# A change to a kernel

A Trainium2 kernel in Tile. Each change is traced through the code before it is run; then its result is given, and at the end why.

## The inputs

From the reference program:

~~~python
D_MODEL = 1024
BATCH = 1
SEQ = 256
DEPTH = 2
GRID_W = 64
CTX_LEN = 256
N_BRANCH = 4
BRANCH_W = 512
GDN_HEADS = 4
GDN_DK = 128
GDN_DV = 128
GDN_CHUNK = 64
SHORT_CONV = 5
CONF_KW = 31
CONF_GROUPS = 4
FFT_GROUPS = 4
SGU_CHUNK = 128
SGU_GROUPS = 4
MOE_GROUPS = 4
MOE_PER_GROUP = 4
N_EXPERTS = MOE_GROUPS * MOE_PER_GROUP
MOE_TOPK = 2
EXPERT_HIDDEN = 512
DN_ALPHA = (2 * DEPTH) ** 0.25
DN_BETA = (8 * DEPTH) ** -0.25
LN_EPS = 1e-6
OFF_Q = 0
OFF_K = OFF_Q + GDN_HEADS * GDN_DK
OFF_V = OFF_K + GDN_HEADS * GDN_DK
OFF_Z = OFF_V + GDN_HEADS * GDN_DV
OFF_A = OFF_Z + GDN_HEADS * GDN_DV
OFF_B = OFF_A + 2 * GDN_HEADS
OFF_CONF = OFF_B + 2 * GDN_HEADS
OFF_FFT = OFF_CONF + 2 * BRANCH_W
OFF_SGU = OFF_FFT + BRANCH_W
OFF_GATE = OFF_SGU + 2 * BRANCH_W
N_IN = OFF_GATE + N_BRANCH * D_MODEL
kernel_name = 'hybrid_gdn_conformer_fnet_sgu_hmoe'
~~~

The reference program's inputs, by name, type and shape:

~~~text
x: float32 [1, 256, 1024]
c: float32 [1, 1024]
ctx: float32 [1, 256, 1024]
c_ctx: float32 [1024]
w_mod: float32 [2, 1024, 6144]
b_mod: float32 [2, 6144]
w_in: float32 [2, 1024, 8720]
b_in: float32 [2, 8720]
gdn_conv_w: float32 [2, 5, 1536]
gdn_a_log: float32 [2, 2, 4]
gdn_dt_bias: float32 [2, 2, 4]
gdn_norm_w: float32 [2, 128]
conf_dw_w: float32 [2, 31, 512]
conf_dw_b: float32 [2, 512]
conf_ln_g: float32 [2, 512]
conf_ln_b: float32 [2, 512]
sgu_ln_g: float32 [2, 512]
sgu_ln_b: float32 [2, 512]
sgu_ws: float32 [2, 4, 128, 128]
sgu_bs: float32 [2, 4, 128]
w_branch: float32 [2, 4, 512, 1024]
w_out: float32 [2, 1024, 1024]
b_out: float32 [2, 1024]
ln1_g: float32 [2, 1024]
ln1_b: float32 [2, 1024]
ln2_g: float32 [2, 1024]
ln2_b: float32 [2, 1024]
router_group_w: float32 [2, 1024, 4]
router_group_b: float32 [2, 4]
router_expert_w: float32 [2, 1024, 16]
router_expert_b: float32 [2, 16]
expert_w_gate: float32 [2, 16, 1024, 512]
expert_w_up: float32 [2, 16, 1024, 512]
expert_w_down: float32 [2, 16, 512, 1024]
~~~

## The kernel

This version passes the check below. Parts that the changes do not touch are left out, as marked.

~~~python
import itertools
import math
from contextlib import ExitStack
import numpy as np
import concourse.bass as bass
import concourse.tile as tile
from concourse import mybir
F32 = mybir.dt.float32
F32R = mybir.dt.float32r
BF16 = mybir.dt.bfloat16
I32 = mybir.dt.int32
AF = mybir.ActivationFunctionType
ALU = mybir.AluOpType
AX = mybir.AxisListType
P = 128
D = 1024
KD = 8
NL = 2
NE = 16
EH = 512
SEQ = 256
EPS = 1e-6
ALPHA = (2 * NL) ** 0.25
PAIRS = ((0, 3), (1, 2))
STEPS = ((0, 0), (1, 0), (1, 1), (0, 1))
O_Q, O_K, O_V, O_Z, O_AB, O_CONF, O_FFT, O_SGU, O_GATE, O_END = (
    0, 512, 1024, 1536, 2048, 2064, 3088, 3600, 4624, 8720)
PART = (("b_cm", 68), ("conv_w", 60), ("norm_w", 1), ("dw_w", 124), ("dw_b", 4), ("cln_g", 4), ("cln_b", 4),
        ("sln_g", 4), ("sln_b", 4), ("b_out", 8))
ROWS = (("dt", 8), ("alog", 8), ("b_ab", 16))
KINDS = ([int(c) for c in "11" "10110101101010"], [int(c) for c in "00" "10101010000000"])
def slot_ranks(kinds):
    heavy = 2
    light = heavy + sum(kinds[2:])
    r = [0, 1]
    for k in kinds[2:]:
        r.append(heavy if k else light)
        heavy, light = heavy + k, light + 1 - k
    return r
SLOT_RANK = [slot_ranks(k) for k in KINDS]
def offsets(spec):
    o, r = 0, {}
    for n, w in spec:
        r[n] = (o, w)
        o += w
    return r, o
PO, NP_ = offsets(PART)
RO, NR_ = offsets(ROWS)
CONST = (("mB", 192), ("A", 512), ("A16", 256), ("mB16", 32), ("nodiag", 64), ("I16", 16), ("bd", 4),
         ("half", 2), ("lvl", 128), ("pre", 256), ("first4", 4), ("key0", 16), ("hoff", 1))
CO, NC_ = offsets(CONST)
CONSTB = (("identb", 128), ("negE", 192), ("posI", 64), ("U", 128), ("meta", 36), ("iota", 128), ("cap", 32))
CB, NCB_ = offsets(CONSTB)
CONSTF = (("cs", 128), ("ct", 256), ("st", 256))
CF, NCF_ = offsets(CONSTF)
def pack(c, spec):
    return np.concatenate([np.asarray(c[n], np.float32).reshape(P, w) for n, w in spec], 1)
# ... lines 58 to 86 left out
    at = 2 * np.pi * ((t * p[None, None, :]) % SEQ) / SEQ
# ... lines 88 to 100 left out
def sincos():
    n, d, gw = SEQ, D, 64
    rows = n // gw
    row = np.broadcast_to(np.arange(rows, dtype=np.float32)[:, None], (rows, gw)).reshape(-1)
    col = np.broadcast_to(np.arange(gw, dtype=np.float32)[None, :], (rows, gw)).reshape(-1)
    q = d // 4
    omega = (np.float32(1.0) / (np.float32(10000.0) ** (np.arange(q, dtype=np.float32) / np.float32(q)))).astype(np.float32)
    def enc(pos):
        a = pos[:, None] * omega[None, :]
        return np.concatenate([np.sin(a), np.cos(a)], -1)
    return np.concatenate([enc(row), enc(col)], -1).astype(np.float32)
# ... lines 112 to 159 left out
class Build:
    RINGS = dict(w=("w", WB), wh=("wh", 4), wl=("wl", 4),
# ... lines 162 to 164 left out
    RINGS_G = dict(vo=("vo", 6), E1=("e1", 3), G1=("e1", 3), G16=("e1", 3), E16=("e1", 3),
                   **{n: ("d2", D2) for n in ("W", "R", "RT", "t1", "vn", "tmp", "o2", "KQ", "Rx", "Ux", "vns", "XU", "wsT", "sbs", "vln")},
                   attnT=("attnT", 2), ZT=("ZT", 2), ktok=("ktok", 2), S=("S", 1), qk=("qk", 1), cx=("cx", 1), RU=("RU", 1), RTU=("RTU", 1), ktmp=("ktmp", 1), k16=("k16", 1), kn16=("kn16", 1))
    RINGS_X = dict(xh=("xh", 1), xl=("xl", 1), merged=("merged", 1), yT=("merged", 1))
    RINGS_W = dict(w2=("w2", 6), xTh=("xT", 4), xTl=("xT", 4), rowt4=("xT", 4), hid=("hid", 2), hidT=("hidT", 2), rowt2=("hidT", 2), ix=("ix", 1), ixd=("ixd", 1), h=("h", 1),
# ... lines 170 to 172 left out
    def __init__(self, tc, a, out, dbg=None):
        self.tc, self.nc, self.a, self.out, self.dbg = tc, tc.nc, a, out, dbg
        self.n = 0
    def nm(self, s):
        self.n += 1
        return f"{s}_{self.n}"
    def sb(self, shape, tag, dtype=F32):
        pool = self.base
        for rings, pl in ((self.RINGS_G, self.poolG), (self.RINGS_X, self.poolX), (self.RINGS_W, self.poolW)):
            if tag in rings:
                pool = pl
                break
        else:
            rings = self.RINGS
        ring, bufs = rings.get(tag, (tag, 1))
        return pool.tile(list(shape), dtype, tag=ring, name=self.nm(tag), bufs=bufs)
    def ps(self, tag="mm"):
        return self.psum.tile([P, 512], F32, tag=tag, name=self.nm("ps" + tag), bufs=4)
    def dump(self, name, ap):
        if self.dbg is not None and name in self.dbg:
            self.nc.sync.dma_start(self.dbg[name], ap)
    def c(self, n):
        o, w = CO[n]
        return self.const[:, o:o + w]
    def cb(self, n):
        o, w = CB[n]
        return self.constb[:, o:o + w]
    def pp(self, n):
        o, w = PO[n]
        return self.part[:, o:o + w]
    def rr(self, n):
        o, w = RO[n]
        return self.rowt[:, o:o + w]
    def run(self):
        tc = self.tc
        with ExitStack() as ctx:
            self.base = ctx.enter_context(tc.tile_pool(name="sb", bufs=1))
            self.poolX = ctx.enter_context(tc.tile_pool(name="x", bufs=1))
            self.poolG = self.poolW = None
            self.psum = ctx.enter_context(tc.tile_pool(name="ps", bufs=4, space=bass.MemoryType.PSUM))
            self.setup()
            for l in range(NL):
                self.layer(l)
    def mm(self, out, lhsT, rhs, start, stop, **k):
        self.nc.tensor.matmul(out, lhsT, rhs, start=start, stop=stop, **k)
    def tr(self, out, in_, p=0):
        self.nc.tensor.transpose(out, in_, self.ident[p:p + in_.shape[0], p:p + in_.shape[0]])
    def tt(self, out, a, b, op=ALU.mult, eng=None):
        (eng or self.nc.vector).tensor_tensor(out, a, b, op)
    def act(self, out, in_, func=AF.Copy, **k):
        self.nc.scalar.activation(out, in_, func, **k)
# ... lines 224 to 245 left out
        self.xs = [[], []]
# ... lines 247 to 254 left out
    def late(self, dst, src):
        self.tc.keep_in_program_order(self.nc.sync.dma_start(dst, src))
    def setup2(self):
        nc = self.nc
        self.late(self.const, self.a["const"])
        self.hbg = self.sb([P, NL, 36], "hbg")
        self.late(self.hbg, self.a["bg"])
        nc.vector.tensor_scalar(self.hbg, self.hbg, 0.5, None, op0=ALU.mult)
        cbf = self.sb([P, NCB_], "xm")
        self.late(cbf, self.a["constb"])
        nc.vector.tensor_copy(self.constb, cbf)
        self.idr = self.sb([4, 4], "idr", F32R)
        self.act(self.idr, self.ident[0:4, 0:4])
    def wload(self, src):
        t = self.sb([P, D], "w")
        self.nc.sync.dma_start(t, src)
        return t
    def split(self, w, pool=False):
        hs = []
        for q in range(2):
            hi, lo = self.sb([P, 512], "wh", F32R), self.sb([P, 512], "wl", F32R)
            self.act(hi, w[:, 512 * q:512 * q + 512])
            self.tt(lo, w[:, 512 * q:512 * q + 512], hi.bitcast(F32), ALU.subtract, eng=self.nc.gpsimd if pool else None)
            hs.append((hi, lo))
        return hs
    def mm3(self, out, sh, sl, mh, ml, first, last):
        self.mm(out, sh, mh, first, False)
        self.mm(out, sh, ml, False, False)
        self.mm(out, sl, mh, False, last)
    def proj(self, l, c, nt, tag="mm"):
        hs = self.split(self.early.pop((l, c), None) or self.wload(self.a["wch"][l, c]))
        pt = self.ps(tag)
        for k in range(KD):
            hi, lo = hs[k // 4]
            s = slice(128 * (k % 4), 128 * (k % 4) + 128)
            self.mm3(pt[:, :nt], hi[:, s], lo[:, s], self.xh[:, k, :nt], self.xl[:, k, :nt], k == 0, k == KD - 1)
        return pt[:, :nt]
    def bias(self, i):
        o = PO["b_cm"][0] + i
        return self.part[:, o:o + 1]
# ... lines 295 to 319 left out
    def mod_tile(self, l, b, hf, k, ring):
        t = self.sb([P, D], ring)
        self.nc.sync.dma_start(t, self.a["wmod"][l, b, hf, k])
        return t
    def mod_group(self, pt, t, g, k):
        m = g % 2
        self.mm(pt[32 * g:32 * g + 32, :], self.silc[:, k, :], t[:, 512 * m:512 * m + 512],
                k == 0, k == KD - 1, tile_position=(0, 32 * g), skip_group_check=True)
    def mod_mm(self, pt, l, b, hf, k, ring):
        t = self.mod_tile(l, b, hf, k, ring)
        for m in range(2):
            self.mod_group(pt, t, 2 * hf + m, k)
# ... lines 332 to 344 left out
        pt = self.ps()
        for cb in range(4):
# ... lines 347 to 356 left out
    def pump(self, n):
        for _ in range(n):
            next(self.bg, None)
    def rsq(self, x, src, scale, bias, eng):
        eng.tensor_scalar(x, src, scale, bias, op0=ALU.mult, op1=ALU.add)
        self.tt(x, x, self.mhalf.to_broadcast(list(x.shape)), ALU.pow, eng=self.nc.gpsimd)
    def norm_stats(self, src, tag):
        nc = self.nc
        st = self.sb([P, 2, 6], tag + "bst")
        ag = self.sb([P, 2], tag + "bag")
        rs = self.sb([P, 1], tag + "brs")
        nc.vector.bn_stats(st[:, 0], src[:, 0:512])
        nc.vector.bn_stats(st[:, 1], src[:, 512:1024])
        nc.vector.bn_aggr(ag, st)
        self.act(rs, ag[:, 1:2], AF.Sqrt, bias=self.eps, scale=1.0)
        nc.vector.reciprocal(rs, rs)
        return ag[:, 0:1], rs
    def norm_rows(self, dst, src, tag=""):
        mu, rs = self.norm_stats(src, tag)
        self.nc.vector.tensor_scalar(dst, src, mu, rs, op0=ALU.subtract, op1=ALU.mult)
    def norm_act(self, dst, src, tag):
        mu, rs = self.norm_stats(src, tag)
        nm = self.sb([P, 1], tag + "nm")
        self.nc.vector.scalar_tensor_tensor(nm, mu, -1.0, rs, op0=ALU.mult, op1=ALU.mult)
        self.act(dst, src, AF.Identity, bias=nm, scale=rs)
    def norm_affine(self, dst, x, g, b, tag, tmp=None):
        mu, rs = self.norm_stats(x, tag)
        t = x if tmp is None else tmp
        self.nc.vector.scalar_tensor_tensor(t, x, mu, g, op0=ALU.subtract, op1=ALU.mult)
        self.nc.vector.scalar_tensor_tensor(dst, t, rs, b, op0=ALU.mult, op1=ALU.add)
    def load_h(self, l, tt, dst, eng=None):
        nc = self.nc
        src = self.hs if l else self.a["h0"]
        nc.gpsimd.dma_start(dst, src[128 * tt:128 * tt + 128, :])
        if l == 0 and tt < 2:
            t = self.sb([P, D], "xm")
            nc.gpsimd.dma_start(t, self.a["pos"][128 * tt:128 * tt + 128, :])
            self.tt(dst, dst, t, ALU.add, eng=eng)
    def mod_start(self):
        self.xh = self.sb([P, KD, 512], "xh", F32R)
        self.xl = self.sb([P, KD, 512], "xl", F32R)
    def mod_in(self, l, s, xs, ks=range(4)):
        nc = self.nc
        for k2 in ks:
            pt = self.ps("mm" if k2 % 2 else "g")
# ... lines 402 to 415 left out
    def mod1(self):
        self.mod_start()
        for k2 in range(4):
            for s in (1, 0):
                self.mod_in(0, s, self.xs[s], (k2,))
    def hilo(self, dst, src, act_src=None):
        self.act(dst[:, 0], src)
        self.tt(dst[:, 1], src, dst[:, 0].bitcast(F32), ALU.subtract)
# ... lines 424 to 426 left out
        for grp, hd in items:
# ... lines 428 to 464 left out
    def qkv_rest(self, l):
        self.qk = self.sb([P, 4, 2, 4, 2, 64], "qk")
        self.vtok = [self.sb([P, 512], "vo") for _ in range(4)]
        order = (1, 2) if l == NL - 1 else (1, 0, 2)
        self.qkv(l, [(g, h) for g in order for h in range(4)])
        for _ in self.npend:
            pass
    def v_out(self, hd, sv):
        pt = self.ps("g")
        svf = sv.rearrange("p s c i -> p (s c i)")
        for tt in range(4):
            self.tr(pt[:, 128 * tt:128 * tt + 128], svf[:, 128 * tt:128 * tt + 128])
        for tt in range(4):
            self.act(self.vtok[tt][:, 128 * hd:128 * hd + 128], pt[:, 128 * tt:128 * tt + 128])
    def qk_norm(self, grp, raws, nseg):
        nc = self.nc
        nt = 256 * nseg
        T = nt // 128
        pt = self.ps("g")
        for hd in range(4):
# ... lines 485 to 490 left out
        pt = self.ps("g")
        for tt in range(T):
# ... lines 493 to 496 left out
        pt = self.ps("g")
        for tt in range(T):
# ... lines 499 to 502 left out
        for hd in range(4):
# ... lines 504 to 513 left out
    def ab_load(self, l):
        w = self.sb([P, KD * 16], "wab")
        self.nc.gpsimd.dma_start(w, self.a["wab"][l].rearrange("p k n -> p (k n)"))
        self.wr = self.sb([P, 2, KD * 16], "wabr", F32R)
        self.hilo(self.wr, w)
    def ab(self, l):
        nc = self.nc
        wr = self.wr
        pt = self.ps()
# ... lines 523 to 527 left out
        pt = self.ps("g")
        for tt in range(4):
# ... lines 530 to 558 left out
        for dst, src in ((self.g, g), (self.beta, b)):
# ... lines 560 to 565 left out
        A = self.c("A").rearrange("p (k n) -> p k n", k=4)
# ... lines 567 to 590 left out
    def kkmat(self, tp, kq):
        pk = self.ps("g")
        seg, pr = tp // 2, tp % 2
        for hd in range(4):
            for hf in range(2):
                ch = self.qk[:, hd, seg, 2 * pr + hf]
                self.mm(pk[64 * hf:64 * hf + 64, 128 * hd:128 * hd + 64 * kq], ch[:, 0, :],
                        ch[:, 0:kq, :].rearrange("p k i -> p (k i)"), True, True, tile_position=(0, 64 * hf))
        return pk.rearrange("p (h k i) -> p h k i", h=4, k=2)
    def gdn_base(self):
        nc = self.nc
        U = self.sb([P, 16, 32], "Ux")
# ... lines 603 to 630 left out
        Q = self.sb([P, 512], "Ux")
        nc.vector.transpose(Q, U.rearrange("p c i -> p (c i)"))
        Qv = Q.rearrange("p (c g r) -> p g c r", c=16, g=2)
        R = self.sb([P, 512], "Ux")
# ... lines 635 to 643 left out
        RT = self.sb([P, 512], "Ux")
# ... lines 645 to 650 left out
    def gdn_pair(self, tp, need_o, home=None):
# ... lines 652 to 657 left out
        A = self.c("A").rearrange("p (k i) -> p k i", k=4)
# ... lines 659 to 664 left out
        XU = self.sb([P, 512], "XU")
# ... lines 666 to 668 left out
        for k in range(nk):
            G = self.sb([P, 4, 64], "G1")
# ... lines 671 to 676 left out
            E = self.sb([P, 4, 64], "E1")
# ... lines 678 to 683 left out
        R, RT = self.sb([P, 512], "Rx"), self.sb([P, 512], "Rx")
        for dst, src in ((R, self.RU), (RT, self.RTU)):
# ... lines 686 to 689 left out
        blocks = [(hf, x) for x in range(8) for hf in range(2)]
        def blockmm(pt, f, first):
            for hf, x in blocks:
                s, c = slice(64 * hf, 64 * hf + 64), slice(64 * x, 64 * x + 64)
                a, b = f(x)
                self.mm(pt[s, c], a[s, c], b[s, c], first, True, skip_group_check=True, tile_position=(64 * hf, 64 * hf))
        for s in range(2):
# ... lines 697 to 699 left out
            W = self.sb([P, 512], "W")
            self.tt(W.rearrange("p (x i) -> p x i", x=8), pt.rearrange("p (x i) -> p x i", x=8), lvl[:, s, None, :].to_broadcast([P, 8, 64]))
            if s == 0:
# ... lines 703 to 709 left out
                R, RT = Rn, RTn
            else:
                p2 = self.ps("g")
                blockmm(p2, lambda x: (W, RT) if x < 4 else (RT, W), True)
                ZT = place(1, "ZT")
# ... lines 715 to 717 left out
        for hd in range(4):
# ... lines 719 to 724 left out
    def gdn_scan(self, seg, prs, S, need_o, need_s):
        nc = self.nc
        for s in range(4):
            pr, hfF = STEPS[s]
            R = prs[pr]
# ... lines 730 to 763 left out
            if upd:
# ... lines 765 to 773 left out
                if first:
                    S = self.sb([P, 2, 4, 128], "S")
# ... lines 776 to 808 left out
    def gdn(self, l, last):
        self.gdn_base()
        self.op = {}
        S = None
        for seg in (1, 0):
# ... lines 814 to 819 left out
            S = self.gdn_scan(seg, prs, S, need_o, seg == 1)
            self.dump(f"S{l}", S)
    def rms_z(self, l, nt):
        nc = self.nc
        T = nt // 128
# ... lines 825 to 835 left out
        for hd in range(4):
# ... lines 837 to 890 left out
    def conf_step(self, nt, n):
        for c in self.conf_conv(n):
            self.posts.append(self.conf_post(nt, c))
        self.posts = [g for g in self.posts if next(g, 0) is None]
    def conf_post(self, nt, c):
# ... lines 896 to 900 left out
        T = nt // 128
        p2 = self.ps()
        for tt in range(T):
# ... lines 904 to 907 left out
        for tt in range(T):
# ... lines 909 to 913 left out
        for tt in range(T):
# ... lines 915 to 917 left out
        for tt in range(T):
# ... lines 919 to 921 left out
    def conf_br(self, l, nt):
        while self.taps or self.posts:
            self.conf_step(nt, len(self.taps))
        br = []
        for c in range(4):
            b = self.sb([P, 2, 512], "br", F32R)
            self.hilo(b[:, :, :nt], self.cx[:, c, :nt])
            br.append(b)
        return br
    def fourier(self, l, nt):
# ... lines 932 to 936 left out
        S = nt // 256
        def project(c):
            pt = self.proj(l, 24 + c, nt)
            x = self.sb([P, 512], "ca")[:, :nt]
            self.act(x, pt, AF.Identity, bias=self.bias(24 + c), scale=1.0)
            return x
        def channels(x):
            As = []
            for s in range(S):
# ... lines 946 to 948 left out
                A = self.sb([P, 2, 2, 128], "fA")
# ... lines 950 to 984 left out
    def sgu(self, l, nt):
        nc = self.nc
        T = nt // 128
# ... lines 988 to 997 left out
        def gelu(i):
            pt = self.proj(l, 28 + i, nt)
            v = self.sb([P, 512], "ca")[:, :nt]
            self.act(v, pt, AF.Gelu_apprx_tanh, bias=self.bias(28 + i), scale=1.0)
            return v
# ... lines 1003 to 1034 left out
        return br
    def merge(self, l, i, br, nt, first):
        nc = self.nc
        for dt in range(8):
# ... lines 1039 to 1056 left out
            if i != 1:
                self.pump(1)
    def row(self, l, kind, i, r, tag="rowt4"):
        t = self.sb([P, D], tag)
        src = self.a["big"][l, i] if kind == "big" else self.mods[l][r, D * i:D * i + D]
        self.nc.gpsimd.dma_start(t, src.partition_broadcast(P))
        return t
    def mix_out(self, l, ntt):
# ... lines 1065 to 1071 left out
        for tt in range(ntt):
            self.load_h(l, tt, self.h[:, tt], nc.gpsimd)
        mh = self.sb([P, KD, 512], "xh", F32R)
# ... lines 1075 to 1086 left out
        def wout(s):
            c = slice(256 * s, 256 * s + 256)
            for dt in range(KD):
                hs = self.split(self.wload(self.a["wout"][l, dt]), pool=s == 0 and ns == 2)
                pt = self.ps()[:, :256]
                for k in range(KD):
                    wh, wl = hs[k // 4]
                    q = slice(128 * (k % 4), 128 * (k % 4) + 128)
                    self.mm3(pt, wh[:, q], wl[:, q], mh[:, k, c], ml[:, k, c], k == 0, k == KD - 1)
                self.act(yT[:, dt, c], pt, AF.Identity, scale=s1[:, dt, s:s + 1], bias=s2[:, dt, s:s + 1])
# ... lines 1097 to 1112 left out
        def logits(tt, x):
            hT = self.sb([P, KD, P], "h2Tt")
            for q in range(2):
                pt = self.ps()
                for k in range(4):
                    self.tr(pt[:, 128 * k:128 * k + 128], x[:, 512 * q + 128 * k:512 * q + 128 * k + 128])
                self.act(hT[:, 4 * q:4 * q + 4, :].rearrange("p k t -> p (k t)"), pt)
            for k in range(KD):
                self.mm(plog[:, 20 * tt:20 * tt + 20], hT[:, k, :], rw[:, k, :], k == 0, k == KD - 1)
        xs = {}
        for s in reversed(range(ns)):
            wout(s)
            for tt in (2 * s, 2 * s + 1):
                xs[tt] = norms(tt)
        for tt in range(2, ntt):
            logits(tt, xs[tt])
        self.pump(1)
        logits(0, xs[0])
        logits(1, xs[1])
        self.pump(3)
        self.plog = plog
        self.dump(f"h1_{l}", self.h[:, :ntt])
    def route(self, l, ntt):
        nc = self.nc
        T = ntt
        v = nc.vector
        lg = self.sb([P, 4, 20], "lg")
        v.tensor_tensor(lg[:, :T], self.plog[:, :20 * T].rearrange("p (t n) -> p t n", t=T), self.rb[:, None, :].to_broadcast([P, T, 20]), ALU.add)
        gl = lg[:, :T, 0:4]
        s4 = lambda n: self.sb([P, 4, 4], n)[:, :T]
        s1 = lambda n: self.sb([P, 4], n)[:, :T]
        b4 = lambda ap: ap[:, :, None].to_broadcast([P, T, 4])
        f4 = self.c("first4")[:, None, :].to_broadcast([P, T, 4])
        def onehot(x, mx, tag):
            o, m = s4(tag), s1(tag + "m")
            v.tensor_tensor(o, x, b4(mx), ALU.is_equal)
            v.tensor_tensor(o, o, f4, ALU.mult)
            v.tensor_reduce(m, o, AX.X, ALU.max)
            v.tensor_tensor(o, o, b4(m), ALU.is_equal)
            return o
        gmx = s1("gmx")
        v.tensor_reduce(gmx, gl, AX.X, ALU.max)
        ohg = onehot(gl, gmx, "ohg")
        tmp = self.sb([P, 4, 16], "rt3")[:, :T]
        v.tensor_tensor(tmp.rearrange("p t (g j) -> p t g j", g=4), lg[:, :T, 4:20].rearrange("p t (g j) -> p t g j", g=4),
                        ohg[:, :, :, None].to_broadcast([P, T, 4, 4]), ALU.mult)
        es = s4("es")
        v.tensor_reduce(es, tmp.rearrange("p t (g j) -> p t j g", g=4), AX.X, ALU.add)
        v1, v2 = s1("v1"), s1("v2")
        v.tensor_reduce(v1, es, AX.X, ALU.max)
        oh1 = onehot(es, v1, "oh1")
        v.scalar_tensor_tensor(es, oh1, -1e30, es, op0=ALU.mult, op1=ALU.add)
        v.tensor_reduce(v2, es, AX.X, ALU.max)
        oh2 = onehot(es, v2, "oh2")
        o12 = s4("o12")
        v.tensor_tensor(o12, oh1, oh2, ALU.add)
        sel = self.sb([P, 4, 16], "selb", BF16)[:, :T]
        v.tensor_tensor(sel.rearrange("p t (g j) -> p t g j", g=4), ohg[:, :, :, None].to_broadcast([P, T, 4, 4]),
                        o12[:, :, None, :].to_broadcast([P, T, 4, 4]), ALU.mult)
        pc = self.ps()
        for tt in range(T):
            for u in range(tt + 1):
                self.mm(pc[:, 16 * tt:16 * tt + 16], self.cb("U") if u == tt else self.onesb, sel[:, u, :], u == 0, u == tt)
        for u in range(T):
            self.mm(pc[:, 64:80], self.onesb, sel[:, u, :], u == 0, u == T - 1)
        posm1 = self.sb([P, 4, 16], "posp")
        v.scalar_tensor_tensor(posm1[:, :T], pc[:, :16 * T].rearrange("p (t e) -> p t e", t=T), 1.0, sel, op0=ALU.add, op1=ALU.mult)
        posm = self.sb([P, 4, 2], "posm")
        v.tensor_scalar(posm[:, :T], posm1[:, :T, 0:2], -1.0, None, op0=ALU.add)
        self.ix, self.m3 = self.sb([P, 16, 2], "ix", I32), self.sb([P, 16, 3], "m3")
        stat = self.stat = self.cb("meta").rearrange("p (t c) -> p t c", t=4)
        self.slots([posm[:, :T, e] for e in range(2)], [stat] * 2, T, self.ix[:, 0:2], self.m3[:, 0:2], not KINDS[l][0])
        cnt = self.sb([P, 16], "cnt")
        v.scalar_tensor_tensor(cnt, pc[:, 64:80], 16.0, self.c("key0"), op0=ALU.mult, op1=ALU.add)
        self.rt = gl, gmx, v1, v2, oh1, oh2, ohg, pc, cnt, posm1
    def rank(self, l):
        v = self.nc.vector
        pc, key = self.rt[-3:-1]
        iota = self.cb("iota")[:, 0:16]
        t3 = self.sb([P, 16, 16], "rt3")
        v.tensor_tensor(t3, key[:, None, :].to_broadcast([P, 16, 16]), key[:, :, None].to_broadcast([P, 16, 16]), ALU.is_gt)
        rank = self.rk = self.sb([P, 16], "rank")
        v.tensor_reduce(rank, t3, AX.X, ALU.add)
        pm = self.sb([P, 16, 16], "rt3")
        v.tensor_tensor(pm, rank[:, None, :].to_broadcast([P, 16, 16]), iota[:, :, None].to_broadcast([P, 16, 16]), ALU.is_equal)
        t3 = self.sb([P, 16, 16], "rt3")
        v.tensor_tensor(t3, pm, pc[:, None, 64:80].to_broadcast([P, 16, 16]), ALU.mult)
        cs = self.cs = self.sb([P, 16], "cs")
        v.tensor_reduce(cs, t3, AX.X, ALU.add)
        v.tensor_tensor(cs, cs, self.cb("cap")[:, 16 * l:16 * l + 16], ALU.subtract)
        mx = self.sb([P, 1], "mx")
        v.tensor_reduce(mx, cs, AX.X, ALU.max)
        self.mxi = self.sb([P, 1], "mxi", I32)
        v.tensor_scalar(self.mxi, mx, 128.0, None, op0=ALU.add)
        t3 = self.sb([P, 16, 16], "rt3")
        v.tensor_tensor(t3, pm, iota[:, None, :].to_broadcast([P, 16, 16]), ALU.mult)
        self.perm = self.sb([P, 16], "perm")
        v.tensor_reduce(self.perm, t3, AX.X, ALU.add)
        self.permi = self.sb([P, 16], "permi", I32)
        v.tensor_copy(self.permi, self.perm)
    def by_rank(self, T):
        v = self.nc.vector
        oh1, oh2, ohg = self.rt[4:7]
        posm1 = self.rt[-1]
        b2 = lambda ap: ap[:, None, :, :].to_broadcast([P, 2, T, 16])
        iota = self.cb("iota")[:, 0:16]
        oe = self.sb([P, 2, 4, 16], "oe")[:, :, :T]
        for i, o in enumerate((oh1, oh2)):
            v.tensor_tensor(oe[:, i].rearrange("p t (g j) -> p t g j", g=4), ohg[:, :, :, None].to_broadcast([P, T, 4, 4]),
                            o[:, :, None, :].to_broadcast([P, T, 4, 4]), ALU.mult)
        t2 = self.sb([P, 2, 4, 16], "rt3")[:, :, :T]
        r12 = self.sb([P, 2, 2, 4], "r12")[:, :, :, :T]
        v.tensor_tensor(t2, oe, b2(posm1[:, :T]), ALU.mult)
        v.tensor_reduce(r12[:, 0], t2, AX.X, ALU.add)
        v.tensor_tensor(t2, oe, self.rk[:, None, None, :].to_broadcast([P, 2, T, 16]), ALU.mult)
        v.tensor_reduce(r12[:, 1], t2, AX.X, ALU.add)
        v.tensor_tensor(oe, iota[:, None, None, :].to_broadcast([P, 2, T, 16]), r12[:, 1, :, :, None].to_broadcast([P, 2, T, 16]), ALU.is_equal)
        v.tensor_tensor(t2, oe, r12[:, 0, :, :, None].to_broadcast([P, 2, T, 16]), ALU.mult)
        ps = self.posm = self.sb([P, 4, 16], "poss")
        v.scalar_tensor_tensor(ps[:, :T], t2[:, 0], -1.0, t2[:, 1], op0=ALU.add, op1=ALU.add)
        return oe
    def weights(self, T, oe):
        nc = self.nc
        v = nc.vector
        s4 = lambda n: self.sb([P, 4, 4], n)[:, :T]
        s1 = lambda n: self.sb([P, 4], n)[:, :T]
        b4 = lambda ap: ap[:, :, None].to_broadcast([P, T, 4])
        gl, gmx, v1, v2 = self.rt[:4]
        stat = self.stat
        tmp = self.sb([P, 4, 16], "rt3")[:, :T]
        gs = s1("gs")
        ex = s4("gex")
        v.tensor_tensor(ex, gl, b4(gmx), ALU.subtract)
        nc.scalar.activation(ex, ex, AF.Exp)
        e2, rc = s1("re2"), s1("rrc")
        v.tensor_tensor(e2, v2, v1, ALU.subtract)
        nc.scalar.activation(e2, e2, AF.Exp)
        v.tensor_reduce(gs, ex, AX.X, ALU.add)
        v.reciprocal(gs, gs)
        v.tensor_scalar(rc, e2, 1.0, None, op0=ALU.add)
        v.reciprocal(rc, rc)
        v.tensor_tensor(rc, rc, gs, ALU.mult)
        v.tensor_tensor(e2, rc, e2, ALU.mult)
        mt = self.meta[:, :T]
        v.tensor_scalar(mt[..., 5], oe[:, 1, :T], -256.0, None, op0=ALU.add)
        for i, w in enumerate((rc, e2)):
            v.tensor_tensor(oe[:, i, :T], oe[:, i, :T], w[:, :, None].to_broadcast([P, T, 16]), ALU.mult)
        v.tensor_tensor(tmp, oe[:, 0, :T], oe[:, 1, :T], ALU.add)
        v.tensor_copy(mt[..., 6], tmp)
        for j in (6, 7):
            v.tensor_tensor(tmp, tmp, mt[..., j], ALU.subtract)
            v.tensor_copy(mt[..., j + 1], tmp)
    def excess(self, l):
        v = self.nc.vector
        iota = self.cb("iota")
        ov, o2 = self.sb([P, 16], "ov"), self.sb([P, 16], "ov2")
        v.tensor_scalar(ov, self.cs, 0.5, None, op0=ALU.is_gt)
        for lim in (128.5, 256.5, 384.5):
            v.tensor_scalar(o2, self.cs, lim, None, op0=ALU.is_gt)
            v.tensor_tensor(ov, ov, o2, ALU.add)
        cum = self.sb([P, 16], "cum")
        t3 = self.sb([P, 16, 16], "rt3")
        v.tensor_tensor(t3, self.c("pre").rearrange("p (a b) -> p a b", a=16), ov[:, None, :].to_broadcast([P, 16, 16]), ALU.mult)
        v.tensor_reduce(cum, t3, AX.X, ALU.add)
        t8 = self.sb([P, 8, 16], "rt3")
        of = self.of = self.sb([P, 3, 8], "of")
        c8 = lambda ap: ap[:, None, :].to_broadcast([P, 8, 16])
        v.tensor_tensor(t8, c8(cum), iota[:, 0:8, None].to_broadcast([P, 8, 16]), ALU.is_le)
        v.tensor_reduce(of[:, 0], t8, AX.X, ALU.add)
        v.tensor_tensor(t8, t8, c8(ov), ALU.mult)
        v.tensor_reduce(of[:, 1], t8, AX.X, ALU.add)
        v.tensor_tensor(of[:, 1], iota[:, 0:8], of[:, 1], ALU.subtract)
        v.tensor_scalar(of[:, 0], of[:, 0], 15.0, None, op0=ALU.min)
        v.tensor_tensor(t8, iota[:, None, 0:16].to_broadcast([P, 8, 16]), of[:, 0, :, None].to_broadcast([P, 8, 16]), ALU.is_equal)
        t9 = self.sb([P, 8, 16], "rt3")
        v.tensor_tensor(t9, t8, c8(self.cb("cap")[:, 16 * l:16 * l + 16]), ALU.mult)
        v.tensor_reduce(of[:, 2], t9, AX.X, ALU.add)
        v.scalar_tensor_tensor(of[:, 1], of[:, 1], 128.0, of[:, 2], op0=ALU.mult, op1=ALU.add)
        v.tensor_tensor(t8, t8, c8(self.perm), ALU.mult)
        v.tensor_reduce(of[:, 2], t8, AX.X, ALU.add)
        self.ofi = self.sb([P, 3, 8], "ofi", I32)
        v.tensor_copy(self.ofi, of)
        self.novi = self.sb([P, 1], "novi", I32)
        v.tensor_copy(self.novi, cum[:, 15:16])
    def slots(self, poss, metas, T, ix, m3, light=False):
        nc = self.nc
        n = len(poss)
        pt = self.ps("g")
        for j, (posm, meta) in enumerate(zip(poss, metas)):
            oh = self.sb([P, 4, P], "oh", BF16)[:, :T]
            for tt in range(T):
                o, i = oh[:, tt], self.cb("iota")
                if light:
                    o, i = o.rearrange("p (h j) -> p h j", h=2), i[:, None, 0:64].to_broadcast([P, 2, 64])
                nc.vector.tensor_scalar(o, i, posm[:, tt:tt + 1], None, op0=ALU.is_equal)
                self.mm(pt[:, 9 * j:9 * j + 9], oh[:, tt, :], meta[:, tt], tt == 0, tt == T - 1)
        nc.vector.tensor_reduce(m3, pt[:, :9 * n].rearrange("p (e a b) -> p e a b", e=n, a=3), AX.X, ALU.add)
        if light:
            nc.vector.tensor_scalar(ix, m3[:, :, 0:2], 2.0, self.c("hoff"), op0=ALU.mult, op1=ALU.add)
        else:
            nc.vector.tensor_scalar(ix, m3[:, :, 0:2], 1024.0, None, op0=ALU.add)
    def light_g(self, ix, T):
        xe = self.sb([P, D], "xe")[:, 0:512]
        self.nc.gpsimd.indirect_dma_start(out=xe, out_offset=None, in_=self.h2s[:, :].rearrange("r (h d) -> (r h) d", h=2),
                                          in_offset=bass.IndirectOffsetOnAxis(ap=ix, axis=0), bounds_check=256 * T - 1, oob_is_err=False)
        return xe
    def light_x(self, xe):
        xT = self.sb([P, KD, P], "xTh")[:, 0:4]
        pt = self.ps("g")
        for k in range(4):
            self.tr(pt[:, 128 * k:128 * k + 128], xe[:, 128 * k:128 * k + 128])
        self.act(xT.rearrange("p k t -> p (k t)"), pt)
        return xT
    def light_hid(self, xT, wsrc):
        pgu = []
        for n in ("expert_w_gate", "expert_w_up"):
            pt = self.ps()
            for u in range(4):
                w = self.wload2(wsrc(n, u))
                for kk in range(2):
                    k = 2 * u + kk
                    for c in range(2):
                        o = 512 * kk + 256 * c
                        self.mm(pt[64 * c:64 * c + 64, 0:256], xT[:, k % 4, 64 * (k // 4):64 * (k // 4) + 64], w[:, o:o + 256],
                                k == 0, k == KD - 1, tile_position=(0, 64 * c), skip_group_check=True)
            pgu.append(pt)
        hid = self.sb([P, EH], "hid")[:, 0:256]
        self.act(hid, pgu[0][:, 0:256], AF.Silu)
        self.tt(hid, hid, pgu[1][:, 0:256])
        pt = self.ps("g")
        for j in range(2):
            self.tr(pt[:, 128 * j:128 * j + 128], hid[:, 128 * j:128 * j + 128])
        hT = self.sb([P, 2, 512], "hidT")[:, 0, 0:256]
        self.nc.vector.tensor_copy(hT, pt[:, 0:256])
        return hT
    def light_out(self, hT, wsrc, w, ix, T):
        py = self.ps()
        for k in range(4):
            t = self.wload2(wsrc("expert_w_down", k))
            o = 128 * (k % 2) + 64 * (k // 2)
            for c in range(2):
                self.mm(py[64 * c:64 * c + 64, :], hT[:, o:o + 64], t[:, 512 * c:512 * c + 512], k == 0, k == 3,
                        tile_position=(0, 64 * c), skip_group_check=True)
        y = self.sb([P, D], "ye")[:, 0:512]
        self.act(y, py, AF.Copy, scale=w)
        self.nc.gpsimd.indirect_dma_start(out=self.ys[:, :].rearrange("r (h d) -> (r h) d", h=2), out_offset=bass.IndirectOffsetOnAxis(ap=ix, axis=0),
                                          in_=y, in_offset=None, bounds_check=512 * T - 1, oob_is_err=False)
    def expert_g(self, ix, T, xe=None):
        xe = self.sb([P, D], "xe") if xe is None else xe
        self.nc.gpsimd.indirect_dma_start(out=xe, out_offset=None, in_=self.h2s[:, :], in_offset=bass.IndirectOffsetOnAxis(ap=ix, axis=0),
                                          bounds_check=128 * T - 1, oob_is_err=False)
        return xe
    def expert_x(self, xe):
        xh = self.sb([P, KD, P], "xTh", F32R)
        xl = self.sb([P, KD, P], "xTl", F32R)
        for q in range(2):
            pt = self.ps("g")
            for k in range(4):
                self.tr(pt[:, 128 * k:128 * k + 128], xe[:, 512 * q + 128 * k:512 * q + 128 * k + 128])
            c = slice(4 * q, 4 * q + 4)
            f = lambda t: t[:, c, :].rearrange("p k t -> p (k t)")
            self.act(f(xh), pt)
            self.tt(f(xl), pt, f(xh).bitcast(F32), ALU.subtract)
        return xh, xl
    def expert_hid(self, x, wsrc):
        xh, xl = x
        pgu = []
        for n in ("expert_w_gate", "expert_w_up"):
            pt = self.ps()
            for u in range(4):
                for kk, (wh, wl) in enumerate(self.split2(self.wload2(wsrc(n, u)))):
                    k = 2 * u + kk
                    self.mm(pt, xh[:, k, :], wh, k == 0, False)
                    self.mm(pt, xl[:, k, :], wh, False, False)
                    self.mm(pt, xh[:, k, :], wl, False, k == KD - 1)
            pgu.append(pt)
        hid = self.sb([P, EH], "hid")
        self.act(hid, pgu[0], AF.Silu)
        self.tt(hid, hid, pgu[1])
        pt = self.ps("g")
        for k in range(4):
            self.tr(pt[:, 128 * k:128 * k + 128], hid[:, 128 * k:128 * k + 128])
        hT = self.sb([P, 2, 512], "hidT", F32R)
        hh, hl = hT[:, 0], hT[:, 1]
        self.act(hh, pt)
        self.tt(hl, pt, hh.bitcast(F32), ALU.subtract)
        return hh, hl
    def expert_out(self, hd, wsrc, w, ix, T, y=None):
        hh, hl = hd
        py = [self.ps(), self.ps()]
        for k in range(4):
            s = slice(128 * k, 128 * k + 128)
            for n, (wh, wl) in enumerate(self.split2(self.wload2(wsrc("expert_w_down", k)))):
                self.mm(py[n], hh[:, s], wh, k == 0, False)
                self.mm(py[n], hl[:, s], wh, False, False)
                self.mm(py[n], hh[:, s], wl, False, k == 3)
        y = self.sb([P, D], "ye") if y is None else y
        for n in range(2):
            self.act(y[:, 512 * n:512 * n + 512], py[n], AF.Copy, scale=w)
        self.nc.gpsimd.indirect_dma_start(out=self.ys[:, :], out_offset=bass.IndirectOffsetOnAxis(ap=ix, axis=0), in_=y, in_offset=None,
                                          bounds_check=256 * T - 1, oob_is_err=False)
    def wload2(self, src):
        if self.hold:
            return self.hold.pop(0)
        r = self.order[self.wi % len(self.order)]
        t = self.sb([P, D], ("w", "w2")[r]) if r < 2 else self.wx[r - 2]
        self.wi += 1
        self.nc.sync.dma_start(t, src)
        return t
    def split2(self, w):
        if self.ready:
            return self.ready.pop(0)
        hs = []
        for q in range(2):
            self.si += 1
            j = self.si % self.sn
            if j < 4:
                hi, lo = self.whx[:, j], self.wlx[:, j]
            else:
                hi, lo = self.sb([P, 512], "wh", F32R), self.sb([P, 512], "wl", F32R)
            self.act(hi, w[:, 512 * q:512 * q + 512])
            self.tt(lo, w[:, 512 * q:512 * q + 512], hi.bitcast(F32), ALU.subtract)
            hs.append((hi, lo))
        return hs
    def moe(self, l, ntt):
        nc, tc = self.nc, self.tc
        T = ntt
        def wsrc(e, dyn):
            def f(n, u):
                if dyn:
                    return self.a[n][l, bass.ds(e, 1), u].rearrange("o p n -> (o p) n")
                return self.a[n][l, e, u]
            return f
        wx = self.sb([P, 8, 512], "xh", F32R)
        self.whx, self.wlx = wx[:, 0:4], wx[:, 4:8]
        w3, w4 = self.sb([P, 4, D], "xl"), self.sb([P, 4, D], "merged")
        self.wx = [w3[:, j] for j in range(4)] + [w4[:, j] for j in range(4)]
        self.wx += [self.h[:, j] for j in range(T, 4)]
        rings = (1, 0, 1, 1, 0, 1, 0, 1, 1, 0, 1) if KINDS[l][0] else (1, 0) * 5 + (1,)
        self.wi, self.order = 0, rings + tuple(range(2, 2 + len(self.wx)))
        kind = KINDS[l]
        srcs = {}
        def wf(e):
            if e not in srcs:
                r = SLOT_RANK[l][e]
                srcs[e] = wsrc(e, False) if e < 2 else wsrc(nc.values_load(self.permi[0:1, r:r + 1], engines=[mybir.EngineType.SP], min_val=0, max_val=NE - 1), True)
            return srcs[e]
        gather = lambda e: (self.expert_g if kind[e] else self.light_g)(self.ix[:, e, 0:1], T)
        getx = lambda e: (self.expert_x if kind[e] else self.light_x)(g.pop(0))
        hid = lambda e, x: (self.expert_hid if kind[e] else self.light_hid)(x, wf(e))
        out = lambda e: (self.expert_out if kind[e] else self.light_out)(hd, wf(e), self.m3[:, e, 2:3], self.ix[:, e, 1:2], T)
        slot = lambda e, p, m: self.slots([p[:, :T, SLOT_RANK[l][e]]], [m], T, self.ix[:, e:e + 1], self.m3[:, e:e + 1], not kind[e])
        self.route(l, T)
        g = [gather(0), gather(1)]
        self.rank(l)
        self.pump(9)
        first = [wsrc(e, False)(n, u) for e in range(2) for n in ("expert_w_gate", "expert_w_up") for u in range(4)]
        first += [wsrc(0, False)("expert_w_down", u) for u in range(4)]
        first = first[:len(self.order)]
        hold = [self.wload2(f) for f in first]
        self.si = -1
        ready = [self.split2(hold[u]) for u in range(4)] if kind[0] else None
        st = self.wi, self.order
        self.wi, self.order = 0, (2, 3, 4, 5)
        self.si, self.sn = -1, 4
        tc.no_sync_barrier()
        most = nc.values_load(self.mxi[0:1, 0:1], min_val=0, max_val=576)
        with tc.If(most > 128):
            self.weights(T, self.by_rank(T))
            self.excess(l)
            nov = nc.values_load(self.novi[0:1, 0:1], min_val=0, max_val=8)
            for j in range(7 if T == 4 else 3):
                with tc.If(nov > j):
                    ev = nc.values_load(self.ofi[0:1, 2, j:j + 1], engines=[mybir.EngineType.SP], min_val=0, max_val=NE - 1)
                    eV = nc.values_load(self.ofi[0:1, 0, j:j + 1], engines=[mybir.EngineType.DVE], min_val=0, max_val=NE - 1)
                    pj = self.sb([P, 4], "pj")[:, :T]
                    nc.vector.tensor_scalar(pj, self.posm[:, :T, bass.ds(eV, 1)].rearrange("p t o -> p (t o)"), self.of[:, 1, j:j + 1], None, op0=ALU.subtract)
                    mj = self.sb([P, 4, 9], "mj", BF16)[:, :T]
                    nc.vector.tensor_copy(mj, self.meta[:, :T, bass.ds(eV, 1)].rearrange("p t o c -> p t (o c)"))
                    ix, m3 = self.sb([P, 1, 2], "ixd", I32), self.sb([P, 1, 3], "m3d")
                    self.slots([pj], [mj], T, ix, m3)
                    x = self.expert_x(self.expert_g(ix[:, 0, 0:1], T, self.wx[4]))
                    hv = self.expert_hid(x, wsrc(ev, True))
                    self.expert_out(hv, wsrc(ev, True), m3[:, 0, 2:3], ix[:, 0, 1:2], T, self.wx[5])
            for t in range(6):
                self.wi, self.order = 0, (2 + t,)
                self.wload2(first[len(rings) + t])
            self.si = -1
            for u in range(2 if kind[0] else 0):
                self.split2(hold[u])
        self.si, self.sn = 2 * 4 - 1, 8
        self.ready = ready
        self.wi, self.order = st
        self.hold = hold
        x, hd = getx(0), None
        oe = self.by_rank(T)
        for e in range(NE):
            if e + 2 < NE:
                slot(e + 2, self.posm, self.meta[:, :T, SLOT_RANK[l][e + 2]] if e else self.stat)
                g.append(gather(e + 2))
            xn = getx(e + 1) if e + 1 < NE else None
            if e == NE - 3:
                rcs = [self.sb([P, 512], "xf") for _ in range(2)]
                for q in range(2):
                    c = slice(512 * q, 512 * q + 512)
                    nc.gpsimd.dma_start(rcs[q][0:2, :], self.a["big"][l, 2:4, c])
                    nc.gpsimd.dma_start(rcs[q][2:4, :], self.mods[l][:, 5 * D + 512 * q:5 * D + 512 * q + 512])
            if e == NE - 1:
                n = self.wi % len(self.order)
                self.wi, self.order = 0, tuple(r for r in self.order[n:] + self.order[:n] if r < 6)
            h2 = hid(e, x)
            if e:
                out(e - 1)
            if e == 0:
                self.weights(T, oe)
                for i in range(3):
                    slot(i, self.posm, self.meta[:, :T, SLOT_RANK[l][i]])
            if e == 1 and l == 0:
                self.prologue(1)
            x, hd = xn, h2
        out(NE - 1)
        rc = self.sb([P, 4, D], "merged")
# ... lines 1535 to 1543 left out
        if l == 0:
            self.mod_start()
            self.ab_load(1)
            self.bg = self.mod_steps(1, (1,), "rowt4", "hid")
        def load(tt):
            r = self.sb([P, D], "w2"), self.sb([P, D], "w2")
            for i, y in enumerate(r):
                nc.sync.dma_start(y, self.ys[256 * tt:256 * tt + 256, :].rearrange("(t i) d -> t i d", i=2)[:, i])
            return r
        ys = [load(0), load(1)]
        for s in range(T // 2):
            xs = []
            for u in range(2):
                tt = 2 * s + u
                ya, yb = ys.pop(0)
                if tt + 2 < T:
                    ys.append(load(tt + 2))
# ... lines 1561 to 1569 left out
                if l == 0:
                    xn = yb
                    self.norm_act(xn, h, f"m{u}")
                    xs.append(xn)
                if s:
                    self.qkv(1, [(0, h) for h in ((0,), (1, 2, 3))[u]])
            if l == 0:
                self.mod_in(1, s, xs)
    modT = {}
    early = {}
    wi = si = 0
    hold = ready = None
    sn = 8
    def prologue(self, l):
        load = self.nc.gpsimd.dma_start
        self.part = self.sb([P, NP_], "part")
        load(self.part, self.a["part"][l])
        self.rowt = self.sb([P, NR_], "rowt")
        load(self.rowt, self.a["rows"][l].partition_broadcast(P))
        self.rw, self.rb = self.sb([P, 160], "rw"), self.sb([P, 20], "rb")
        load(self.rw, self.a["rw"][l])
        load(self.rb, self.a["rb"][l].partition_broadcast(P))
        self.raws = [[], []]
        self.vpend = self.npend = None
    def layer(self, l):
# ... lines 1595 to 1604 left out
        with tc.tile_pool(name=f"g{l}", bufs=1) as self.poolG:
# ... lines 1606 to 1617 left out
            self.conf_in(l, nt, (2, 3))
            self.merge(l, 3, self.sgu(l, nt), nt, False)
            self.merge(l, 0, self.rms_z(l, nt), nt, False)
            br = self.conf_br(l, nt)
        with tc.tile_pool(name=f"w{l}", bufs=1) as self.poolW:
            self.merge(l, 1, br, nt, False)
            self.mix_out(l, ntt)
            self.moe(l, ntt)
def kernel(**inputs):
# ... lines 1627 to 1631 left out
    for n, v in arrs.items():
        arrays[f"in_{n}_dram"] = v
        a[n] = nc.dram_tensor(f"in_{n}_dram", v.shape, mybir.dt.from_np(v.dtype), kind="ExternalInput").ap()
    out = nc.dram_tensor("out_0_dram", (SEQ, D), F32, kind="ExternalOutput").ap()
# ... lines 1636 to 1640 left out
~~~

## The check

Each version is built for the chip and then run in the instruction-level simulator with its race detector on. The run must end, and the outputs must be finite and agree with the reference within bounds. A version can fail by a data race, a semaphore race, a deadlock, NaN or inf, wrong values, a read of memory that it has not written, or a refusal by the build. The simulator fills memory that was never written with NaN and refuses most reads of bytes that still belong to an earlier tile. Tile gives a tile its slot at its first write; tiles of one tag take their slots in the order in which the code first writes them, while other ready work may be reordered; a deadlock over slots is found when the kernel is built.

## Change 1, to the kernel above

~~~diff
--- before.py
+++ after.py
@@ -1131,6 +1131,7 @@
         logits(1, xs[1])
         self.pump(3)
         self.plog = plog
+        self.h2t = xs
         self.dump(f"h1_{l}", self.h[:, :ntt])
     def route(self, l, ntt):
         nc = self.nc
@@ -1182,6 +1183,7 @@
         self.ix, self.m3 = self.sb([P, 16, 2], "ix", I32), self.sb([P, 16, 3], "m3")
         stat = self.stat = self.cb("meta").rearrange("p (t c) -> p t c", t=4)
         self.slots([posm[:, :T, e] for e in range(2)], [stat] * 2, T, self.ix[:, 0:2], self.m3[:, 0:2], not KINDS[l][0])
+        self.posm0 = posm[:, :T, 0]
         cnt = self.sb([P, 16], "cnt")
         v.scalar_tensor_tensor(cnt, pc[:, 64:80], 16.0, self.c("key0"), op0=ALU.mult, op1=ALU.add)
         self.rt = gl, gmx, v1, v2, oh1, oh2, ohg, pc, cnt, posm1
@@ -1316,6 +1318,18 @@
         self.nc.gpsimd.indirect_dma_start(out=xe, out_offset=None, in_=self.h2s[:, :].rearrange("r (h d) -> (r h) d", h=2),
                                           in_offset=bass.IndirectOffsetOnAxis(ap=ix, axis=0), bounds_check=256 * T - 1, oob_is_err=False)
         return xe
+    def light_x0(self, T):
+        xT = self.sb([P, KD, P], "xTh")[:, 0:4]
+        oh = self.sb([P, 4, P], "oh")[:, :T, 0:64]
+        for tt in range(T):
+            self.nc.vector.tensor_scalar(oh[:, tt], self.cb("iota")[:, 0:64], self.posm0[:, tt:tt + 1], None, op0=ALU.is_equal)
+        pt = self.ps("g")
+        for k in range(KD):
+            o = 128 * (k % 4) + 64 * (k // 4)
+            for tt in range(T):
+                self.mm(pt[:, o:o + 64], self.h2t[tt][:, 128 * k:128 * k + 128], oh[:, tt], tt == 0, tt == T - 1, skip_group_check=True)
+        self.act(xT.rearrange("p k t -> p (k t)"), pt)
+        return xT
     def light_x(self, xe):
         xT = self.sb([P, KD, P], "xTh")[:, 0:4]
         pt = self.ps("g")
@@ -1412,8 +1426,8 @@
         self.nc.gpsimd.indirect_dma_start(out=self.ys[:, :], out_offset=bass.IndirectOffsetOnAxis(ap=ix, axis=0), in_=y, in_offset=None,
                                           bounds_check=256 * T - 1, oob_is_err=False)
     def wload2(self, src):
-        if self.hold:
-            return self.hold.pop(0)
+        if any(src is t for t in self.hold):
+            return src
         r = self.order[self.wi % len(self.order)]
         t = self.sb([P, D], ("w", "w2")[r]) if r < 2 else self.wx[r - 2]
         self.wi += 1
@@ -1426,7 +1440,7 @@
         for q in range(2):
             self.si += 1
             j = self.si % self.sn
-            if j < 4:
+            if j < 4 and self.whx is not None:
                 hi, lo = self.whx[:, j], self.wlx[:, j]
             else:
                 hi, lo = self.sb([P, 512], "wh", F32R), self.sb([P, 512], "wl", F32R)
@@ -1437,17 +1451,23 @@
     def moe(self, l, ntt):
         nc, tc = self.nc, self.tc
         T = ntt
+        held = {}
         def wsrc(e, dyn):
             def f(n, u):
                 if dyn:
                     return self.a[n][l, bass.ds(e, 1), u].rearrange("o p n -> (o p) n")
-                return self.a[n][l, e, u]
+                return held.pop((e, n, u), self.a[n][l, e, u])
             return f
-        wx = self.sb([P, 8, 512], "xh", F32R)
-        self.whx, self.wlx = wx[:, 0:4], wx[:, 4:8]
+        if KINDS[l][0]:
+            wx = self.sb([P, 8, 512], "xh", F32R)
+            self.whx, self.wlx = wx[:, 0:4], wx[:, 4:8]
         w3, w4 = self.sb([P, 4, D], "xl"), self.sb([P, 4, D], "merged")
         self.wx = [w3[:, j] for j in range(4)] + [w4[:, j] for j in range(4)]
         self.wx += [self.h[:, j] for j in range(T, 4)]
+        if not KINDS[l][0]:
+            self.whx = None
+            w5 = self.sb([P, 4, D], "xh")
+            self.wx += [w5[:, j] for j in range(4)]
         rings = (1, 0, 1, 1, 0, 1, 0, 1, 1, 0, 1) if KINDS[l][0] else (1, 0) * 5 + (1,)
         self.wi, self.order = 0, rings + tuple(range(2, 2 + len(self.wx)))
         kind = KINDS[l]
@@ -1463,13 +1483,17 @@
         out = lambda e: (self.expert_out if kind[e] else self.light_out)(hd, wf(e), self.m3[:, e, 2:3], self.ix[:, e, 1:2], T)
         slot = lambda e, p, m: self.slots([p[:, :T, SLOT_RANK[l][e]]], [m], T, self.ix[:, e:e + 1], self.m3[:, e:e + 1], not kind[e])
         self.route(l, T)
-        g = [gather(0), gather(1)]
+        g = [gather(0), gather(1)] if kind[0] else [gather(1)]
+        x0 = None if kind[0] else self.light_x0(T)
         self.rank(l)
         self.pump(9)
-        first = [wsrc(e, False)(n, u) for e in range(2) for n in ("expert_w_gate", "expert_w_up") for u in range(4)]
-        first += [wsrc(0, False)("expert_w_down", u) for u in range(4)]
-        first = first[:len(self.order)]
+        keys = [(e, n, u) for e in range(2) for n in ("expert_w_gate", "expert_w_up") for u in range(4)]
+        keys += [(e, "expert_w_down", u) for e in range(2) for u in range(4)]
+        keys = keys[:len(self.order)]
+        first = [wsrc(e, False)(n, u) for e, n, u in keys]
         hold = [self.wload2(f) for f in first]
+        held.update(zip(keys, hold))
+        self.hold = hold
         self.si = -1
         ready = [self.split2(hold[u]) for u in range(4)] if kind[0] else None
         st = self.wi, self.order
@@ -1477,6 +1501,7 @@
         self.si, self.sn = -1, 4
         tc.no_sync_barrier()
         most = nc.values_load(self.mxi[0:1, 0:1], min_val=0, max_val=576)
+        h0 = None if kind[0] else hid(0, x0)
         with tc.If(most > 128):
             self.weights(T, self.by_rank(T))
             self.excess(l)
@@ -1503,8 +1528,7 @@
         self.si, self.sn = 2 * 4 - 1, 8
         self.ready = ready
         self.wi, self.order = st
-        self.hold = hold
-        x, hd = getx(0), None
+        x, hd = getx(0) if x0 is None else x0, None
         oe = self.by_rank(T)
         for e in range(NE):
             if e + 2 < NE:
@@ -1520,7 +1544,7 @@
             if e == NE - 1:
                 n = self.wi % len(self.order)
                 self.wi, self.order = 0, tuple(r for r in self.order[n:] + self.order[:n] if r < 6)
-            h2 = hid(e, x)
+            h2 = h0 if e == 0 and h0 is not None else hid(e, x)
             if e:
                 out(e - 1)
             if e == 0:
@@ -1578,7 +1602,8 @@
     modT = {}
     early = {}
     wi = si = 0
-    hold = ready = None
+    hold = ()
+    ready = None
     sn = 8
     def prologue(self, l):
         load = self.nc.gpsimd.dma_start
~~~

### Trace

1. Hunks in order.
- `mix_out`: keeps `self.h2t = xs`, the tiles from `norms`.
- `route`: keeps `self.posm0 = posm[:, :T, 0]`.
- New `light_x0`: an `xTh` tile (ring `xT`, 4 slots), an fp32 `oh` tile, one PSUM tile of tag `g`, `8*T` matmuls, one activation.
- `wload2`: returns `src` when it is one of `self.hold`, with no popping.
- `split2`: `whx`/`wlx` are used only when `self.whx is not None`.
- `moe` head: dict `held`; in the light layer tag `xh` becomes `w5`, four more weight buffers in `self.wx`.
- `gather(0)` is replaced by `light_x0` when `kind[0]` is 0.
- `first` is built from `keys`, with expert 1's down tiles added.
- `h0 = hid(0, x0)` is traced before `tc.If(most > 128)`.
- The main loop takes `x0` and `h0`.
- Class default `hold = ()`.

2. Which layer runs what. `KINDS[0]` begins "11" and `KINDS[1]` begins "00", so the light path is layer 1. `layer` is left out; `7 if T == 4 else 3` and `range(T, 4)` indicate T = 4 in layer 0 and T = 2 in layer 1.

3. Layer 0. `rings` has 11 entries and `self.wx` 8, so `order` has 19. `keys[:19]` is 16 gate/up tiles and three down tiles of expert 0, the same list as before. `wsrc(e, False)` pops by key in `hid(0)`, `hid(1)` and `out(0)`, which was the old pop order. Inside the `If`, `wsrc(ev, True)` gives DRAM patterns, and `first[...]` was built while `held` was empty, so `any(src is t ...)` is false and real loads are issued. Stale `self.hold` entries in layer 1 are never the same objects as new sources. This layer's instruction stream is unchanged.

4. Layer 1 buffers. `self.wx` holds 4 (`w3`) + 4 (`w4`) + 2 (`h[:, 2]`, `h[:, 3]`) + 4 (`w5`) = 14, so `order` has 11 + 14 = 25 entries. `keys` has 16 + 8 = 24.
- Keys 0 to 7 (expert 0 gate/up) and 8 to 10 land in ring tiles: six `w2`, five `w`, as before.
- Keys 11 to 15 land in `wx[0..4]`, expert 0 down in `wx[5..8]`, expert 1 down in `wx[9..12]`.
- `st` keeps `wi` = 24, so the next load goes to `wx[13]` and then wraps to the rings.
- `w5` is 4 × 1024 × 4 = 16,384 bytes per partition, equal to 8 × 512 × 4 for the old `xh` tile.

5. Does the `If` body spoil a held buffer? It loads through `order` (2, 3, 4, 5), that is `wx[0..3]`, and uses `wx[4]` and `wx[5]` as `xe` and `y`. The loop `for t in range(6)` reloads `first[11..16]` into `wx[0..5]`, which matches step 4 key for key. `wx[6..13]` are not touched there. With `whx` None, `split2` takes `wh`/`wl` ring tiles that are written and read wholly inside the block; `ready` is None in this layer, so no such tile is held across it.

6. `light_x0`, values. The old `light_g` reads `h2s` as `(r h) d` at index `2*m3 + hoff`, with the one-hot repeated over `h=2`. Partition `64h + j` therefore holds half h of slot j's token, and `light_x` yields `xT[p, k, 64h + j] = x[tok_j, 512h + 128k + p]`. `light_hid` reads chunk k at `xT[:, k % 4, 64 * (k // 4)...]`. The new offset `o = 128 * (k % 4) + 64 * (k // 4)` gives 0 for k = 0, 384 for k = 3, 64 for k = 4 and 448 for k = 7, which is the same layout. The eight ranges cover all 512 columns that the activation reads. An unrouted token has `posm` = -1 and matches no iota value, so empty slots come out as zero. That `xs[tt]` holds the same rows as `h2s` is decided in `norms`, which is left out; `logits` uses `xs[tt]` as the router input.

7. `light_x0`, accumulation. Each k is one group: `tt == 0` starts, `tt == 1` adds, before the next k begins. The Trainium skill (PSUM — Partial Sum Buffer) states that a first matmul clears the written-bits of the bank but not the data, and warns against two groups open at once. Matmuls complete in program order, so only one group is ever open and finished columns keep their values. Operands: `h2t` slice [128, 128] fp32 in SBUF, `oh[:, tt]` [128, 64] fp32 in SBUF, the same dtype pair as in `logits`. `oh` grows from 1,024 to 2,048 bytes; the total cannot be formed because the ring sizes are left out.

8. Lifetime of `h2t`. The `xs` tiles are now released only after `light_x0`'s matmuls, which need `posm` from `route`. Their tag is set in `norms` and is left out. If it were `xe` with few slots, `gather(1)` would wait on those matmuls, which need only `route`, `oh`, `xT` and a `g` bank, so no cycle forms there. If it were `w2`, the held loads would start later, still without a cycle.

9. Ring `xT` and `hidT` across the `If`. `x0` is consumed by `hid(0, x0)` before the block. Inside, `expert_x` takes two of four `xT` slots. `h0` is `hT` of tag `hidT`, `hidT=("hidT", 2)`, written before the block and read by `out(0)` at e = 1. Each `j` body allocates one `hidT` tile and finishes with it in `expert_out`, so the second slot serves them in turn. After the block, `hid(1)` takes the second slot, `out(0)` frees `h0`, and `hid(2)` follows. Two slots suffice.

10. PSUM. `pc` holds one `mm` slot until `rank`. `hid(0)` takes two more and frees them on `Silu` and `tt`. In `light_hid` row tile 0 is used with column tiles 0 and 64, so no two row tiles share a bank. These matmuls sit after `tc.no_sync_barrier()` and before the `If`, and depend only on the held loads and `x0`, all traced earlier.

11. Moved work. `getx(0)` is skipped by `getx(0) if x0 is None else x0`, so `g` = [gather(1)]; at e = 0 `gather(2)` is appended and `getx(1)` pops `gather(1)`, which is aligned. `ix[:, 0, 0]` loses its reader and is later rewritten by `slot(0)`. `hid(0)` needs no `meta`. `out(0)` still follows `weights` and `slot(0..2)`. `wf(0)` involves no register load.

12. Buffer rotation after the block. `hid(2)` loads `wx[13]` and seven ring tiles, whose slots were freed by `hid(0)`. `out(1)` pops held tiles. `hid(3)` takes four ring tiles and `wx[0..3]`; `out(2)` takes `wx[4..7]`; `hid(4)` takes `wx[8..13]` and two ring tiles. Each overwrite is traced after the last read of the old content. Every `wload2` result is read before the next call, so the wrap is safe. At e = 15, `r < 6` drops `w4`, `h` and `w5`. `mod_start` reallocates `xh` only under `l == 0`.

13. Weighing. No traced step leads to a failure. Remaining risks rank as: an SBUF refusal from the 1 KiB growth of `oh`, a slot deadlock from the longer life of `xs` or from `h0` across the `If`, and a mismatch of `xs` with `h2s`, all resting on left-out lines. The riskiest new access is `self.h2t[tt]` in `light_x0`; Tile orders it before the tile's release, and the line `o = 128 * (k % 4) + 64 * (k // 4)` closes the layout. The forecast is a pass.

Verdict before the run: it passes the check (chance of passing: 72 in 100).

### Result

The version deadlocked.

~~~text
DeadlockException: Deadlock detected!
Tile hidT_3447_18172 (needed by I-17904, BassTileConditionalBlock from kernel.py::1505) is waiting for a slot of tag 'hidT' of pool 'w1' (bufs=2); only 1 of that tag's slots is held (by hidT_3382_17902), but this control-flow block can't start until as many are free as its body uses.
If the tiles on a line above must be live at the same time, raise bufs= for their tag or give some of them another tag.
  line 1661, in kernel: with tile.TileContext(nc) as tc:
~~~

## Trying a fix

The block made at line 1505, `with tc.If(most > 128):`, cannot start: tag `hidT` has `bufs=2`, one slot is held by `hidT_3382_17902`, and the body needs more than the one left. The added `h0 = None if kind[0] else hid(0, x0)` ends in `light_hid`, whose `hT` takes that slot. Its reader is `out(0)` at e = 1, after the block. The body's `expert_hid` tiles, among them `hidT_3447_18172`, use the same ring, and the block reserves its whole demand beforehand, so step 9's reuse of one slot fails. The repair here is to keep `h0` outside this ring. `self.wx[-1]`, likely `w5[:, 3]` with T = 2, is free: 24 held tiles fill everything before it, the block never touches it, and its next load comes in `hid(2)`, after `out(0)`. Each further slot of this ring would cost 4,096 bytes per partition.

~~~diff
--- before.py
+++ after.py
@@ -1338,5 +1338,5 @@
         self.act(xT.rearrange("p k t -> p (k t)"), pt)
         return xT
-    def light_hid(self, xT, wsrc):
+    def light_hid(self, xT, wsrc, hT=None):
         pgu = []
         for n in ("expert_w_gate", "expert_w_up"):
@@ -1357,5 +1357,5 @@
         for j in range(2):
             self.tr(pt[:, 128 * j:128 * j + 128], hid[:, 128 * j:128 * j + 128])
-        hT = self.sb([P, 2, 512], "hidT")[:, 0, 0:256]
+        hT = self.sb([P, 2, 512], "hidT")[:, 0, 0:256] if hT is None else hT
         self.nc.vector.tensor_copy(hT, pt[:, 0:256])
         return hT
@@ -1502,5 +1502,5 @@
         tc.no_sync_barrier()
         most = nc.values_load(self.mxi[0:1, 0:1], min_val=0, max_val=576)
-        h0 = None if kind[0] else hid(0, x0)
+        h0 = None if kind[0] else self.light_hid(x0, wf(0), self.wx[-1][:, 0:256])
         with tc.If(most > 128):
             self.weights(T, self.by_rank(T))
~~~

No `hidT` slot is held when the block starts, so both are free for its body. `h0` sits in fp32 columns of `w5`, a tile already held for expert 1's down weights, and no space is added. The first load of `hid(2)` overwrites it and waits for `out(0)`, which needs only held weights, so no cycle forms. Remaining risks are the doubled `oh` tile, the longer life of `xs`, and another ring that the block reserves whole, such as `xT`, `wh` or `wl`. Chance of passing: 77 in 100.

The patched version passed the check.

The run confirms that the check passes with `h0` outside the `hidT` ring; it was not run on a chip. The patch cures the fault for the check and keeps the change. It gives up an overlap: the load into `wx[13]` now waits for `out(0)`. "needs only held weights" is false: `out(0)` also reads `self.m3` and `self.ix`. T = 2, which keeps `self.wx[-1]` unheld, rests on left-out lines.

## Why change 1 failed

The rule comes from the message: this conditional block can't start until as many slots of tag `hidT` are free as its body uses. The body runs `for j in range(7 if T == 4 else 3)`, and each trip's `expert_hid` allocates a `hidT` tile. That is at least three. The message says that only one of the two slots is held and that the block still cannot start, so the block asks for both slots. Before the change `hid(0)` ran after the block, so no expert's `hidT` tile crossed it.

On a chip. The build stops while the instructions are being ordered, so no program exists and nothing reaches a chip.

The trace in hindsight. Step 9 reached the place and closed it wrongly: "so the second slot serves them in turn" and "Two slots suffice." It assumed that one free slot is enough for the block, as it would be in straight-line code, and never counted the block's demand at entry.

The printed code hinted at the constraint. Before the block it sets `self.wi, self.order = 0, (2, 3, 4, 5)` and `self.si, self.sn = -1, 4`, and it passes `self.wx[4]` and `self.wx[5]` as buffers, which keeps the body off rings such as `w`, `w2` and `xe`, whose tiles cross the block.

Step 13 listed "`h0` across the `If`" but called it "resting on left-out lines"; the ring size, the loop and the allocation are printed. Step 9's "two of four `xT` slots" likely undercounts in the same way, without harm, since `x0` has its last reader before the block. Step 4's count of 24 keys against 25 entries of `order` holds if T is 2, and the patched version uses the buffer that this leaves over.

To carry over. When a change moves a tile's first write ahead of a `tc.If` and leaves its reader after it, count the tiles of that tag in the whole body, nested blocks included, against the slots free at entry, not against one tile at a time. The demand seems to be capped at the tag's `bufs`, since the same body passes with three `hidT` tiles when both slots are free.
